# A change to a kernel

A Trainium2 kernel in raw Bass. Each change is traced through the code before it is run; then its result is given, and at the end why.

## The inputs

From the reference program:

~~~python
D_MODEL = 1024
BATCH = 1
SEQ = 256
DEPTH = 2
N_EVEN = (DEPTH + 1) // 2
N_ODD = DEPTH // 2
D_A = D_MODEL // 2
D_B = D_MODEL // 2
CONV_A = 31
CONV_B = 3
D_IN_EVEN = 2 * D_A + 3 * D_B
D_RNN = D_MODEL
RNN_BLOCK = 256
RNN_HEADS = D_RNN // RNN_BLOCK
CONV_C = 4
LRU_C = 8.0
N_EXPERTS = 16
N_EXPERT_GROUPS = 4
EXPERTS_PER_GROUP = N_EXPERTS // N_EXPERT_GROUPS
TOP_K = 2
D_EXPERT = D_MODEL
MOE_BLOCK = 128
LN_EPS = 1e-5
ALPHA = (2.0 * DEPTH) ** 0.25
BETA = (8.0 * DEPTH) ** -0.25
HEAD_DIM = 64
A_HEADS = 4
IDX_HEADS = 8
IDX_DIM = 64
DSA_TOPK_MAX = 256
DSA_IDX_SCALE = (IDX_HEADS ** -0.5) * (IDX_DIM ** -0.5)
B_HEADS = 4
MOBA_BLOCK = 256
MOBA_TOPK = 3
MOBA_Q_CHUNK = 64
C_HEADS = 8
Q_BLOCK = 128
D_FF = 2816
ROPE_THETA = 10000.0
RMS_EPS = 1e-6
A_WIDTH = A_HEADS * HEAD_DIM
B_WIDTH = B_HEADS * HEAD_DIM
C_WIDTH = C_HEADS * HEAD_DIM
MIX_WIDTH = A_WIDTH + B_WIDTH + C_WIDTH
IN_WIDTH = sum(IN_SIZES)
_drawn_inputs = setup_inputs
def setup_inputs(seed=0):
    out = dict(first_inputs(seed))
    for name, value in second_inputs(seed + 1).items():
        if name != "x":
            out[name + "_2"] = value
    return out
def setup_inputs(seed=0):
    import zlib
    import numpy as np
    out = dict(_drawn_inputs(seed))
    spreads = {}
    factors = {'even_a_ln_g': 2.682,
     'even_a_ln_b': 2.754,
     'odd_b_gate_a': 7.209,
     'odd_b_gate_x': 6.414,
     'a_q_norm_2': 6.952,
     'a_k_norm_2': 7.623,
     'b_q_norm_2': 7.714,
     'b_k_norm_2': 7.604,
     'c_q_norm_2': 6.119,
     'c_k_norm_2': 6.311}
    for name, (base, spread) in spreads.items():
        noise = np.random.default_rng([zlib.crc32(name.encode()), seed]).standard_normal(out[name].shape)
        drawn = base * np.exp(spread * noise) if base else spread * noise
        out[name] = __import__('jax').numpy.asarray(drawn.astype(out[name].dtype))
    for name, factor in factors.items():
        out[name] = (out[name] * factor).astype(out[name].dtype)
    return out
~~~

## The kernel

This version passes the check below. Parts that the changes do not touch are left out, as marked.

~~~python
from contextlib import ExitStack
import concourse.bass as bass
from concourse import mybir
ALU = mybir.AluOpType
ACT = mybir.ActivationFunctionType
AX = mybir.AxisListType.X
F32 = mybir.dt.float32
F32R = mybir.dt.float32r
I32 = mybir.dt.int32
P = 128
SEQ = 256
TB = SEQ // P
D = 1024
KC = D // P
# ... lines 15 to 78 left out
C_ODD_OUT = C_ODD_IN + 2 * (2 * D // 512)
# ... lines 80 to 125 left out
def build_program(nc, A, out):
    ctx = ExitStack()
    with ctx:
        base = (nc.sbuf_base + 63) // 64 * 64
        place = [base]
        def at(name, shape, dt=F32):
            cols = 1
            for s in shape[1:]:
                cols *= s
            t = nc.alloc_sbuf_tensor_at(name, shape, dt, offset=place[0])
            place[0] += (cols * 4 + 31) // 32 * 32
            assert place[0] <= nc.sbuf_usable_end, name
            return t
        def sem(name):
            return ctx.enter_context(nc.semaphore(name))
        raw_base = place[0]
        raw = [at(f"raw{i}", [P, SLOT]) for i in range(RAW_SLOTS)]
        split_base = place[0]
        w_hi = [at(f"w_hi{i}", [P, SLOT], F32R) for i in range(SPLIT_SLOTS)]
        w_lo = [at(f"w_lo{i}", [P, SLOT], F32R) for i in range(SPLIT_SLOTS)]
        x = at("x", [P, TB, D])
        xt_base = place[0]
# ... lines 148 to 166 left out
        rmeps = at("rmeps", [P, 1])
        onec = at("onec", [P, 1])
        stats = at("stats", [P, TB, 2, 6])
        mv = at("mv", [P, TB, 2])
        std = at("std", [P, TB])
        squares = at("squares", [P, 4])
        rstd = at("rstd", [P, TB])
        nmr = at("nmr", [P, TB])
        sp8 = at("sp8", [P, 8])
        spt = at("spt", [P, 4, 8])
        head_gain = at("head_gain", [P, 4, HD])
        c_gain = at("c_gain", [P, 2])
        fb = at("fb", [P, C_HEADS])
        count_i = at("count_i", [P, 1], I32)
        region = place[0]
        xp = nc.alloc_sbuf_tensor_at("xp", [P, TB, D], F32, offset=region)
        lng = at("lng", [P, D])
        lnb = at("lnb", [P, D])
        region1 = place[0]
        place[0] = region1
        aT = at("aT", [P, 4, CONV_A - 1 + SEQ])
        bxT = at("bxT", [P, 4, CONV_B - 1 + SEQ])
        bbT = at("bbT", [P, 4, SEQ])
        first_xT = nc.alloc_sbuf_tensor_at("first_xT", [P, 4, SEQ], F32, offset=place[0])
        ca = at("ca", [P, 4, SEQ])
        cb = at("cb", [P, 4, SEQ])
        a2 = at("a2", [P, 4, SEQ])
        an = nc.alloc_sbuf_tensor_at("an", [P, TB, D_A], F32, offset=place[0])
        taps = at("taps", [P, 4, 2, SEQ])
        vrows = [at(f"vrows{i}", [P, P]) for i in range(len(VEC_SETS))]
        router_bias = at("router_bias", [P, KC, DEPTH, NE])
        u_even = at("u_even", [P, TB, EVEN_IN])
        place[0] = region1
        u_rec = at("u_rec", [P, 2, TB, 512])
        place[0] = region1
        lru_a = at("lru_a", [P, 4, SEQ])
        lru_t = at("lru_t", [P, 4, SEQ])
        at_conv = place[0]
        xrT = at("xrT", [P, KC, CONV_C - 1 + SEQ])
        after_conv = place[0]
        place[0] = at_conv
        lru_r = at("lru_r", [P, KC, SEQ])
        place[0] = after_conv
        xc = at("xc", [P, KC, SEQ])
        whole_xT = nc.alloc_sbuf_tensor_at("whole_xT", [P, KC, SEQ], F32, offset=place[0])
        lru_i = at("lru_i", [P, KC, SEQ])
        after_odd = place[0]
        place[0] = (nc.sbuf_usable_end - 2 * SLOT * 4) // 32 * 32
        gate_w = [at(f"gate_w{i}", [P, SLOT]) for i in range(2)]
        place[0] = region
        yT = nc.alloc_sbuf_tensor_at("yT", [P, KC, SEQ], F32, offset=region)
        u_gate = at("u_gate", [P, 2, TB, 512])
        place[0] = region1
        xe = [at(f"xe{i}", [P, KC, 2 * CAP]) for i in range(2)]
        picks = at("picks", [P, 4, TB, P])
        pick = [picks[:, i] for i in range(4)]
        pickT = at("pickT", [P, SEQ])
        gslot = at("gslot", [P, 1])
        hid = at("hid", [P, 512])
        heT = at("heT", [P, KC, CAP])
        gated = Y = hid
        raw_xT = nc.alloc_sbuf_tensor_at("raw_xT", [P, KC, SEQ], F32, offset=xt_base)
        prob = at("prob", [P, TB, NE])
        rmax = at("rmax", [P, TB])
        rsum = at("rsum", [P, TB])
        cmp = at("cmp", [P, TB * NG, 4, 8])
        rank = at("rank", [P, TB, NE])
        top2 = at("top2", [P, TB, NE])
        gscore = at("gscore", [P, TB, NG])
        grank = at("grank", [P, TB, NG])
        gcmp = at("gcmp", [P, TB, NG, 2 * NG])
        chosen = at("chosen", [P, TB, NE])
        pos = at("pos", [P, TB, NE])
        gate = at("gate", [P, TB, NE])
        count_max = at("count_max", [P, 1])
        own_base = place[0]
        own = [at(f"moe_own{i}", [P, MOE_ROWS * D]) for i in range(MOE_OWN)]
        assert after_odd <= own_base + MOE_ROWS * D * 4
        def over(name, n, offset):
            return [nc.alloc_sbuf_tensor_at(f"{name}{i}", [P, MOE_ROWS * D], F32, offset=offset + i * MOE_ROWS * D * 4) for i in range(n)]
# ... lines 247 to 259 stand in the diff
        QKT = at("QKT", [P, 20, SEQ])
        after_qkt = place[0]
        QK = at("QK", [P, TB, 2560])
        hsum = at("hsum", [P, TB, NORM_HEADS])
        hrs = at("hrs", [P, TB, NORM_HEADS])
        lf = at("lf", [P, TB, C_HEADS])
        lft = at("lft", [P, TB, C_HEADS])
        iws = at("iws", [P, TB, 8])
        top8 = at("top8", [P, TB, 8, 8])
        amax = at("amax", [P, 8, 4])
        asum = at("asum", [P, 8, 4])
        nlf = at("nlf", [P, TB, C_HEADS])
        after_mix = place[0]
        place[0] = after_qkt
        attn = at("attn", [P, TB, D])
        Sb = at("Sb", [P, 2, 4, SEQ])
        PT = at("PT", [P, 4, SEQ])
        place[0] = after_qkt
        place[0] = after_mix
        dsa_mask = nc.alloc_sbuf_tensor_at("dsa_mask", [P, TB, SEQ], F32R, offset=place[0])
        dsa_bias = at("dsa_bias", [P, TB, SEQ])
        score = at("score", [P, TB, SEQ])
        QKT_BYTES = 20 * SEQ * 4
        rt_p = nc.alloc_sbuf_tensor_at("rt_p", [P, TB, 8 * HD], F32, offset=after_qkt - QKT_BYTES)
        rt_d = nc.alloc_sbuf_tensor_at("rt_d", [P, TB, 8 * HD], F32, offset=after_qkt - QKT_BYTES + 8192)
        sq = nc.alloc_sbuf_tensor_at("sq", [P, TB, 16 * HD], F32, offset=after_qkt - QKT_BYTES + 12288)
        def in_proj(name, b, col, shape, dt=F32):
            return nc.alloc_sbuf_tensor_at(name, shape, dt, offset=region + 4 * (IN_WIDTH * b + col))
        ident_r = in_proj("ident_r", 0, AQ, [P, P], F32R)
        causal_r = in_proj("causal_r", 0, AQ + P, [P, P], F32R)
        score2 = in_proj("score2", 1, AQ, [P, SEQ])
        decay_rows = in_proj("decay_rows", 0, CQ, [P, C_HEADS // 2, SEQ])
        nlf_wide = in_proj("nlf_wide", 1, CQ, [P, TB, C_HEADS // 2, P])
        acc = ctx.enter_context(nc.psum_tensor("acc", [P, 4, 512], F32))
        W = ctx.enter_context(nc.psum_tensor("W", [P, 4, 512], F32))
        landed = [sem(f"landed{i}") for i in range(RAW_SLOTS)]
        hi_ready = sem("hi_ready")
        lo_ready = sem("lo_ready")
        used = sem("used")
        x_in = sem("x_in")
        small_in = sem("small_in")
        consts = sem("consts")
        ident_ok = sem("ident_ok")
        vec_ps = sem("vec_ps")
        vecs_ok = sem("vecs_ok")
        wr_ok = sem("wr_ok")
        xt_ps, xt_hi_s, xt_lo_s = sem("xt_ps"), sem("xt_hi_s"), sem("xt_lo_s")
        tm_act = sem("tm_act")
        vec_in = sem("vec_in")
        ln_in = sem("ln_in")
        ln_mv, ln_std, ln_rs = sem("ln_mv"), sem("ln_std"), sem("ln_rs")
        ln_acc0, ln_raw, ln_turned, ln_copied = sem("ln_acc0"), sem("ln_raw"), sem("ln_turned"), sem("ln_copied")
        ln_x0 = sem("ln_x0")
        x_ready = sem("x_ready")
        ev = {n: sem("ev_" + n) for n in ("pad", "a", "bx", "tp", "tr", "product", "summed", "conv", "back", "mv", "std", "an", "an_ps", "silu", "done")}
        od = {n: sem("od_" + n) for n in ("pad", "tp", "tr", "xc", "gates_in", "gates", "ri", "nla", "exp", "m2", "sqrt", "done", "sp", "sp2")}
        rt = {n: sem("rt_" + n) for n in ("sums", "logits", "max", "exp", "chosen", "ranks", "ready")}
        me = {n: sem("me_" + n) for n in ("xp", "pick", "ga", "xe", "pt", "pte", "sg", "h", "tr", "hT", "y", "sc")}
        moe_landed = [sem(f"moe_landed{i}") for i in range(MOE_SLOTS)]
        moe_used = sem("moe_used")
        rm = {n: sem("rm_" + n) for n in ("ssd", "std", "rs", "xa", "xd", "acc0", "x0", "x1a")}
        ff = {n: sem("ff_" + n) for n in ("first", "gate", "sg", "h", "hT")}
        mx = {n: sem("mx_" + n) for n in ("in", "sq", "ss", "std", "copied", "blank", "qkp", "qkd", "dup", "qkt", "qkta", "is", "relu",
                                          "bias", "wide", "decay", "decay_sb", "z", "ln", "s", "sb", "p", "t", "te", "o", "at", "cg", "ib")}
        ov = [{n: sem(f"ov{i}_" + n) for n in ("landed", "free", "tensor", "scalar", "vector")} for i in range(DEPTH)]
        stored = sem("stored")
        block = ctx.enter_context(nc.Block())
        def slot_of(c):
            return c.base % RAW_SLOTS
        def split_slot(c):
            return c.base % SPLIT_SLOTS
        def landed_count(c):
            return N(16 * (c.base // RAW_SLOTS + 1), *[(r, 16 * (k // RAW_SLOTS)) for r, k in c.terms])
        def moe_count(layer, m):
            slot = m % MOE_SLOTS
            a_layer = len(range(slot, MOE_LAYER, MOE_SLOTS))
            return 16 * (layer * a_layer + m // MOE_SLOTS + 1)
        def raw_freed(layer, i):
            return ring_freed(layer, MOE_RAW_AT + i // 2)
        def ring_freed(layer, slot):
            return MOE_LAYER * layer + MOE_LAYER - 1 - (MOE_LAYER - 1 - slot) % MOE_SLOTS + 1
# ... lines 341 to 391 left out
        def _(sp):
# ... lines 393 to 410 left out
            def out_projection(c0, w):
                for i, k in enumerate(OUT_ORDER):
                    load(c0 + i, rows(w, k * P, 1, 0, D), (1, D))
            def out_pairs(c0, w, order):
                for i in range(OUT_CHUNKS):
                    load(c0 + i, rows(w, order[2 * i] * P, 2, 0, D), (2, D))
# ... lines 417 to 462 left out
            def ffn(c0, l, which):
# ... lines 464 to 472 left out
                def down(c, j):
                    src = wd[bass.ds(j * FF_COLS, FF_COLS), :].rearrange("(k p) n -> p k n", p=P)
                    load(c, src, (2, D))
# ... lines 476 to 512 left out
            projection(N(C_ODD_IN), A["odd_w_in"][0], 2 * D // 512, 512, 3, order=ODD_GROUPS, whole=2)
# ... lines 514 to 603 left out
        def _(act):
# ... lines 605 to 851 left out
            def rms(call, at0, gain, between=None):
                own = slice(0, 512)
                act.wait_ge(rm["x0"], (call + 1).v)
                s.activation(sg[:].rearrange("p f t -> p (f t)"), x[:, 0, own], ACT.Square, scale=D ** -0.5, accum_out=squares[:, 0:1])
# ... lines 856 to 861 left out
                s.activation(sg[:].rearrange("p f t -> p (f t)"), x[:, 1, own], ACT.Square, scale=D ** -0.5, accum_out=squares[:, 2:3])
# ... lines 863 to 866 left out
            def mean_squares(call):
                act.wait_ge(x_ready, (call + X_LAYERS).v)
                for b in range(TB):
                    s.activation(sq[:, b, :], x[:, b, :], ACT.Square, scale=D ** -0.5, accum_out=squares[:, b:b + 1])
# ... lines 871 to 899 left out
            def mixer(l, c0):
# ... lines 901 to 964 left out
                split(c + 16, D)
# ... lines 966 to 969 left out
                split(c + 17, D)
# ... lines 971 to 974 left out
                split(c + 18, D)
# ... lines 976 to 1001 left out
                split(c0 + (C_MIX_OUT + AHEAD), D)
                attention_halves((3,))
                split(c0 + (C_MIX_OUT + 1 + AHEAD), D)
                root_table()
                for k in range(2, KC - 1):
                    split(c0 + (C_MIX_OUT + k + AHEAD), D if k + AHEAD < KC else SLOT)
# ... lines 1008 to 1025 left out
        def _(dve):
# ... lines 1027 to 1388 left out
            def square_half(b):
                v.tensor_tensor_reduce(hb[:].rearrange("p f t -> p (f t)"), x[:, b, 512:], x[:, b, 512:], 1.0 / D, RMS_EPS, ALU.mult, ALU.add,
# ... lines 1391 to 1396 left out
            def inverse_root(count, b, signal):
# ... lines 1398 to 1400 left out
                v.tensor_scalar(inv_root[:, b, :], ident[:], rstd[:, b:b + 1], None, ALU.mult).then_inc(signal, 1)
# ... lines 1402 to 1414 left out
            def ffn(c0, g0, last):
# ... lines 1416 to 1422 left out
                def hidden(parity, f, n):
# ... lines 1424 to 1426 left out
                    hi, lo = hT_hi[:, parity, f, :], hT_lo[:, parity, f, :]
# ... lines 1428 to 1454 left out
            def mixer(l, c0):
# ... lines 1456 to 1583 left out
                rest(c + 16, D)
# ... lines 1585 to 1593 left out
                rest(c + 17, D)
                best_keys(0, 2, 4)
                rest(c + 18, D)
                maxima(0)
                maxima(1)
                for u in range(8):
# ... lines 1600 to 1610 left out
                    if u == 7:
                        rest(c0 + (C_MIX_OUT + AHEAD), D)
                    finish(u)
                attention_rests((3,))
                for k in range(1, KC - 2):
                    rest(c0 + (C_MIX_OUT + k + AHEAD), D if k + AHEAD < KC else SLOT)
# ... lines 1617 to 1643 left out
        def _(pe):
# ... lines 1645 to 1651 left out
            def turn_scaled(call, b, ready):
                pe.wait_ge(*ready)
                for kc in range(KC):
                    last = t.matmul(turned_pair(call, kc)[:, b * P:(b + 1) * P], x[:, b, kc * P:(kc + 1) * P], inv_root[:, b, :], start=True, stop=True)
# ... lines 1656 to 1681 left out
            def into_acc(c, kn, a_hi, a_lo, first, final, ends=None, midway=None, sums=acc):
# ... lines 1683 to 1685 left out
                for k, b in steps:
                    tok = slice(b * P, (b + 1) * P)
                    st, sp_ = first and k == 0, final and k == kn - 1
                    for n in range(2):
                        cols = slice(k * D + 512 * n, k * D + 512 * (n + 1))
                        t.matmul(sums[:, 2 * b + n, :], a_hi(k)[:, tok], hi[:, cols], start=st, stop=False)
                        t.matmul(sums[:, 2 * b + n, :], a_hi(k)[:, tok], lo[:, cols], start=False, stop=False)
                    for n in range(2):
                        cols = slice(k * D + 512 * n, k * D + 512 * (n + 1))
# ... lines 1695 to 1830 left out
            def experts(layer):
# ... lines 1832 to 1858 left out
                def chunk(m, bank, stationary, q):
                    pe.wait_ge(moe_landed[m % MOE_SLOTS], moe_count(layer, m))
                    for k in range(MOE_ROWS):
                        last = halves(bank, stationary, MOE_ROWS * q + k, moe_ring[m % MOE_SLOTS], k * D)
# ... lines 1863 to 1989 left out
            def ffn(c0, h0, call, norm_count, midway=None):
# ... lines 1991 to 2011 left out
                def down(c, parity, n, first, final, midway=None):
                    pe.wait_ge(ff["hT"], n.v)
                    into_acc(c, 2, lambda k: hT_hi[:, parity, k, :], lambda k: hT_lo[:, parity, k, :], first, final, rm["acc0"] if final else None, midway)
# ... lines 2015 to 2193 left out
_OUT = (1, SEQ, D)
# ... lines 2195 to 2209 left out
~~~

## The check

Each version is built for the chip and then run in the instruction-level simulator with its race detector on. The run must end, and the outputs must be finite and agree with the reference within bounds. A version can fail by a data race, a semaphore race, a deadlock, NaN or inf, wrong values, a read of memory that it has not written, or a refusal by the build. The simulator fills memory that was never written with NaN and refuses most reads of bytes that still belong to an earlier tile.

## Change 1, to the kernel above

~~~diff
--- before.py
+++ after.py
@@ -247,13 +247,13 @@
         moe_ring = over("moe_split", SPLIT_SLOTS, split_base) + own + over("moe_raw", RAW_SLOTS // 2, raw_base) + over("moe_xt", 1, xt_base)
         ov_raw = own[0][:, 0:D]
         place[0] = region
-        xn = at("xn", [P, TB, D])
         gate_sum = at("gate_sum", [P, 2, SEQ])
+        place[0] += (xt_base - place[0]) % 16384
+        hT_both = at("hT_both", [P, 2, 2, 2, SEQ], F32R)
+        hT_hi, hT_lo = hT_both[:, :, :, 0], hT_both[:, :, :, 1]
         up_sum = at("up_sum", [P, 2, SEQ])
         sg = at("sg", [P, 2, SEQ])
         hb = at("hb", [P, 2, SEQ])
-        hT_hi = at("hT_hi", [P, 2, 2, SEQ], F32R)
-        hT_lo = at("hT_lo", [P, 2, 2, SEQ], F32R)
         inv_root = at("inv_root", [P, TB, P])
         place[0] = region
         proj = at("proj", [P, TB, IN_WIDTH])
~~~

### Trace

1. The diff has one hunk, in the allocation block.
 - `xn`, `[P, TB, D]`, 8192 bytes a partition at `region`, is deleted.
 - `gate_sum`, 2048 bytes, moves from `region + 8192` to `region`.
 - A pad of `(xt_base - place[0]) % 16384` bytes is inserted.
 - `hT_both`, `[P, 2, 2, 2, SEQ]` F32R, is added. `hT_hi` and `hT_lo` become views of it, and their two separate allocations go.
 - `up_sum`, `sg`, `hb` and `inv_root` get new addresses. No semaphore, PSUM bank, loop or engine instruction is altered.

2. Does anything still name `xn`? The printed normalisation reads `x`: `s.activation(sg..., x[:, 0, own], ...)`, `v.tensor_tensor_reduce(hb..., x[:, b, 512:], ...)`, and `t.matmul(turned_pair(call, kc)..., x[:, b, ...], inv_root[:, b, :], ...)`. The scale is carried by `inv_root`, so a normalised copy has no role in these lines. No printed line uses `xn`; a use in omitted lines cannot be excluded.

3. Are the views equivalent to the old tensors? The old `hT_hi` had shape `[P, 2, 2, SEQ]`. `hT_both[:, :, :, 0]` fixes the third free dimension and leaves `[P, 2, 2, SEQ]`, with element steps 1024 for parity, 512 for f and 1 for t. `hT_lo` starts 256 elements later.
 For parity 0, f 0, hi is elements 0..255 and lo is 256..511. For parity 0, f 1, hi is 512..767 and lo 768..1023. For parity 1, f 1, lo is 1792..2047, the end of the 8192 bytes. No pair overlaps.
 Writers take `hT_hi[:, parity, f, :], hT_lo[:, parity, f, :]`; readers take `hT_hi[:, parity, k, :]` and then `[:, tok]`. Each is one unit-step run along a partition, and the dtype remains F32R. Slicing a view again is ordinary access-pattern use. The same names are written and read, so the bytes agree.

4. Is the pad legal? Python's modulo is nonnegative. Allocations advance in multiples of 32 from a base aligned to 64, so the pad is at most 16352 and keeps 4-byte alignment. The Trainium skill's SBUF page requires an operand to start at a multiple of its element size, which holds.

5. How far does the group reach? Old: 8192 + 4·2048 + 2·4096 + 1024 = 25600 bytes. New without pad: 2048 + 8192 + 3·2048 + 1024 = 17408, so at most 33760 with the pad. `place[0] = region` follows at once, so later buffers do not move. `proj`, then `QKT` at 20480 bytes, then `QK` at 20480 start from the same `region`, so capacity is not threatened.

6. Can new addresses clash with mixer buffers? `gate_sum` now covers the start of `proj`, where `ident_r`, `causal_r` or scores may lie, and a long pad might put `hb` or `inv_root` into the start of `QKT`.
 For the FFN norm, ACT writes `sg` only after `act.wait_ge(rm["x0"], ...)`. That name and `into_acc(..., rm["acc0"] if final ...)` place it behind a finished accumulation and residual, which depends on attention having read its inputs. The exact incrementing line for the mixer is omitted.

7. Can the next mixer overwrite FFN data early? `proj` needs the turned `x`, which needs the FFN result and hence the `down` matmuls that read `hT`. `mean_squares` waits for `x_ready` before writing `sq`.
 `sq` is at `QKT + 12288`. `proj` has `IN_WIDTH` = 3792 columns, so at least 3072 columns for two blocks, 24576 bytes. `sq` thus begins at or beyond `region + 36864`, above the greatest new end of 33760. `inv_root` therefore cannot meet `sq`.

8. Is `inv_root` consumed before `proj` or `rt_p` covers it? `turn_scaled` reads both halves on PE, and the projections need all of the turned input before their results can be evacuated. The Trainium skill's TensorE page says matmuls start and complete in program order. So later `proj` evacuation, and rotary work after it, follows those reads.

9. Does `gate_sum` now touch live `lng`, `lnb` or `xp`? All three begin in `region..region + 8191`. They belong to the first program's norms and experts, and the mixer's `proj` covers that same span. No printed second-program line reads them; their omitted transfers leave a small risk.

10. The riskiest new access is `gate_sum` at `region`. The likely closing fact is that the FFN stands behind its `x0` chain. No certain fault appears; the doubt is an omitted use of `xn` or of the first 8192 bytes. The forecast is a pass.

Verdict before the run: it passes the check (chance of passing: 83 in 100).

### Result

The version passed the check. It also gave the right result on a Trainium2 chip.

## Why change 1 passed

A near version read memory that it had not written, or went out of bounds:

~~~text
RuntimeError: Attempt to read data for sbuf tensor lng_95 (id: 52) accessed memory that's potentially conflicting with
  - inv_root_155 (line 135, 
~~~

From that version to this one:

~~~diff
--- before.py
+++ after.py
@@ -249,5 +249,4 @@
         place[0] = region
         gate_sum = at("gate_sum", [P, 2, SEQ])
-        inv_root = at("inv_root", [P, TB, P])
         place[0] += (xt_base - place[0]) % 16384
         hT_both = at("hT_both", [P, 2, 2, 2, SEQ], F32R)
@@ -256,4 +255,5 @@
         sg = at("sg", [P, 2, SEQ])
         hb = at("hb", [P, 2, SEQ])
+        inv_root = at("inv_root", [P, TB, P])
         place[0] = region
         proj = at("proj", [P, TB, IN_WIDTH])
~~~

The place that could most easily have broken is the span still used by the norm gains. `lng` and `lnb` are allocated from `region` and fill bytes 0 to 4095 and 4096 to 8191. Deleting `xn` drops `gate_sum` into that span, and the head of `hT_both` too if the pad is under 6144 bytes.

The line that keeps it right is `inv_root = at("inv_root", [P, TB, P])` standing after `hb`. Before it come 2048 bytes of `gate_sum`, a nonnegative pad, 8192 of `hT_both` and 6144 of `up_sum`, `sg` and `hb`. So `inv_root` starts at least 16384 bytes past `region`, clear of both gains.

In the near version the same line followed `gate_sum`, at bytes 2048 to 3071, inside `lng`. The message names this pair: a read of `lng_95` met bytes in conflict with `inv_root_155`. The likely moment is the first norm of the second program, where `inverse_root` writes one block's scale while the last layer norm still reads `lng`; those reads are left out.

`gate_sum` also lies over `lng`, but it likely serves only the FFN, which comes after the last layer norm's reads. The rule, that live buffers may not share bytes, comes from the message and the addresses in the code.

The trace in hindsight. The pass was forecast, but the decisive place was missed. Step 9 came nearest: it asked about `lng` and `lnb`, yet only for `gate_sum`, although `hT_both` too starts below byte 8192 when the pad is short. Step 10's "The riskiest new access is `gate_sum` at `region`" is misplaced: the near run shows `inv_root` as the dangerous buffer, and it is clear of the gains here because it starts at least 16384 bytes past `region`, while `lnb` ends at 8192. Steps 6 to 8 tested `inv_root` against `QKT`, `sq`, `proj` and `rt_p`, never against the gains, and no step tested it against the first program's buffers that start at `region1`.

The counts 25600, 17408, 33760 and 36864 recount correctly. Steps 2, 6 and 9 rested on left-out lines; the pass settles for the simulator that no use of `xn` remains and that `gate_sum` over `lng` is ordered. The result also reports a right run on the chip.

To carry over. When a deleted buffer lets hand-placed scratch slide down onto an older overlay, compute each moved buffer's byte range and compare it with every earlier tenant, taking first the buffer written earliest in the new phase.
